# Mixer in-projection: second buffer for the rotary half-swap between ScalarE and VectorE, with the forget-gate and key half-copy steps moved in the issue order

A Trainium2 kernel in raw Bass, reviewed for correctness before it was run.

## The reference

~~~python
import math
import jax, jax.numpy as jnp
from jax import lax
import numpy as np
D_MODEL = 1024
BATCH = 1
SEQ = 512
DEPTH = 2
CHUNK = 64
HEAD_DIM = 64
ROPE_THETA = 10000.0
EPS = 1e-6
NEG = -1e30
SWA_WINDOW = 128
SWA_CHUNKS = SWA_WINDOW // CHUNK
SWA_Q_HEADS = 8
SWA_KV_HEADS = 2
SWA_GROUP = SWA_Q_HEADS // SWA_KV_HEADS
SWA_WIDTH = SWA_Q_HEADS * HEAD_DIM
SWA_KV_WIDTH = SWA_KV_HEADS * HEAD_DIM
SSM_WIDTH = 256
SSM_GROUP_CH = 16
SSM_GROUPS = SSM_WIDTH // SSM_GROUP_CH
SSM_STATE = 64
SSM_DT_MIN = 1e-3
SSM_DT_MAX = 1e-1
FOX_HEADS = 4
FOX_WIDTH = FOX_HEADS * HEAD_DIM
FOX_BLOCK = 128
MIX_WIDTH = SWA_WIDTH + SSM_WIDTH + FOX_WIDTH
D_FF = 2816
IN_SIZES = (SWA_WIDTH, SWA_KV_WIDTH, SWA_KV_WIDTH, SSM_WIDTH, FOX_WIDTH, FOX_WIDTH, FOX_WIDTH, FOX_HEADS)
IN_WIDTH = sum(IN_SIZES)
IN_SPLITS = tuple(int(s) for s in np.cumsum(IN_SIZES)[:-1])
MIX_SPLITS = (SWA_WIDTH, SWA_WIDTH + SSM_WIDTH)
kernel_name = "hymba_swa_s5_fox_macaron_trunk"
def rms_norm(x, g):
    xf = x.astype(jnp.float32)
    y = xf * lax.rsqrt(jnp.mean(xf * xf, axis=-1, keepdims=True) + EPS)
    return (y * g.astype(jnp.float32)).astype(x.dtype)
def swiglu(x, w_gate, w_up, w_down):
    return (jax.nn.silu(x @ w_gate) * (x @ w_up)) @ w_down
def rope_tables(seq):
    pos = jnp.arange(seq, dtype=jnp.float32)
    inv = ROPE_THETA ** (-jnp.arange(0, HEAD_DIM, 2, dtype=jnp.float32) / HEAD_DIM)
    ang = pos[:, None] * inv[None, :]
    return jnp.cos(ang), jnp.sin(ang)
def apply_rope(x, cos, sin):
    xf = x.astype(jnp.float32)
    x1, x2 = jnp.split(xf, 2, axis=-1)
    c = cos[None, :, None, :]
    s = sin[None, :, None, :]
    return jnp.concatenate([x1 * c - x2 * s, x2 * c + x1 * s], axis=-1).astype(x.dtype)
def shift_chunks(t, o):
    if o == 0:
        return t
    return jnp.concatenate([jnp.zeros_like(t[:, :o]), t[:, :-o]], axis=1)
def swa_sink_attention(q, k, v, sinks, cos, sin):
    bsz, seq = q.shape[0], q.shape[1]
    nc = seq // CHUNK
    q = apply_rope(q.reshape(bsz, seq, SWA_Q_HEADS, HEAD_DIM), cos, sin)
    k = apply_rope(k.reshape(bsz, seq, SWA_KV_HEADS, HEAD_DIM), cos, sin)
    q = q.reshape(bsz, nc, CHUNK, SWA_KV_HEADS, SWA_GROUP, HEAD_DIM)
    kc = k.reshape(bsz, nc, CHUNK, SWA_KV_HEADS, HEAD_DIM)
    vc = v.reshape(bsz, nc, CHUNK, SWA_KV_HEADS, HEAD_DIM)
    offsets = range(SWA_CHUNKS - 1, -1, -1)
    kb = jnp.concatenate([shift_chunks(kc, o) for o in offsets], axis=2)
    vb = jnp.concatenate([shift_chunks(vc, o) for o in offsets], axis=2)
    key_off = jnp.repeat(jnp.arange(SWA_CHUNKS - 1, -1, -1), CHUNK)
    valid = (jnp.arange(nc)[:, None] - key_off[None, :]) >= 0
    s = jnp.einsum('bnqhgd,bnkhd->bnhgqk', q, kb).astype(jnp.float32) * (HEAD_DIM ** -0.5)
    s = jnp.where(valid[None, :, None, None, None, :], s, NEG)
    sink = jnp.broadcast_to(
        sinks.astype(jnp.float32).reshape(1, 1, SWA_KV_HEADS, SWA_GROUP, 1, 1), s.shape[:-1] + (1,))
    p = jax.nn.softmax(jnp.concatenate([s, sink], axis=-1), axis=-1)[..., :-1]
    o = jnp.einsum('bnhgqk,bnkhd->bnqhgd', p.astype(vb.dtype), vb)
    return o.reshape(bsz, seq, SWA_WIDTH)
def _complex_affine_combine(e1, e2):
    a1r, a1i, b1r, b1i = e1
    a2r, a2i, b2r, b2i = e2
    ar = a2r * a1r - a2i * a1i
    ai = a2r * a1i + a2i * a1r
    br = a2r * b1r - a2i * b1i + b2r
    bi = a2r * b1i + a2i * b1r + b2i
    return (ar, ai, br, bi)
def s5_mixer(u, lam_re, lam_im, log_dt, b_re, b_im, c_re, c_im, d_skip, glu_w, glu_b):
    bsz, seq = u.shape[0], u.shape[1]
    f32 = jnp.float32
    uf = u.astype(f32).reshape(bsz, seq, SSM_GROUPS, SSM_GROUP_CH)
    lr = jnp.minimum(lam_re.astype(f32), -1e-4)
    li = lam_im.astype(f32)
    dt = jnp.exp(log_dt.astype(f32))[:, None]
    mag = jnp.exp(lr * dt)
    ab_re = mag * jnp.cos(li * dt)
    ab_im = mag * jnp.sin(li * dt)
    den = lr * lr + li * li
    nr = ab_re - 1.0
    ni = ab_im
    z_re = (nr * lr + ni * li) / den
    z_im = (ni * lr - nr * li) / den
    br, bi = b_re.astype(f32), b_im.astype(f32)
    bb_re = z_re[..., None] * br - z_im[..., None] * bi
    bb_im = z_re[..., None] * bi + z_im[..., None] * br
    bu_re = jnp.einsum('gpc,bsgc->bsgp', bb_re, uf)
    bu_im = jnp.einsum('gpc,bsgc->bsgp', bb_im, uf)
    a_re = jnp.broadcast_to(ab_re, bu_re.shape)
    a_im = jnp.broadcast_to(ab_im, bu_im.shape)
    _, _, h_re, h_im = lax.associative_scan(_complex_affine_combine, (a_re, a_im, bu_re, bu_im), axis=1)
    y = (jnp.einsum('gcp,bsgp->bsgc', c_re.astype(f32), h_re)
         - jnp.einsum('gcp,bsgp->bsgc', c_im.astype(f32), h_im))
    y = y.reshape(bsz, seq, SSM_WIDTH) + d_skip.astype(f32) * uf.reshape(bsz, seq, SSM_WIDTH)
    y = jax.nn.gelu(y)
    y = y * jax.nn.sigmoid(y @ glu_w.astype(f32) + glu_b.astype(f32))
    return y.astype(u.dtype)
def fox_attention(q, k, v, f_logit, f_bias):
    bsz, seq = q.shape[0], q.shape[1]
    nb = seq // FOX_BLOCK
    q = q.reshape(bsz, seq, FOX_HEADS, HEAD_DIM)
    k = k.reshape(bsz, seq, FOX_HEADS, HEAD_DIM)
    v = v.reshape(bsz, seq, FOX_HEADS, HEAD_DIM)
    logf = jax.nn.log_sigmoid(f_logit.astype(jnp.float32) + f_bias.astype(jnp.float32))
    cum = jnp.cumsum(logf, axis=1)
    cum_k = cum.transpose(0, 2, 1)
    qb = q.reshape(bsz, nb, FOX_BLOCK, FOX_HEADS, HEAD_DIM).transpose(1, 0, 2, 3, 4)
    cb = cum.reshape(bsz, nb, FOX_BLOCK, FOX_HEADS).transpose(1, 0, 3, 2)
    key_pos = jnp.arange(seq)
    scale = HEAD_DIM ** -0.5
    def block(args):
        q_blk, c_blk, i = args
        s = jnp.einsum('bqhd,bkhd->bhqk', q_blk, k).astype(jnp.float32) * scale
        s = s + c_blk[..., None] - cum_k[:, :, None, :]
        q_pos = i * FOX_BLOCK + jnp.arange(FOX_BLOCK)
        s = jnp.where(key_pos[None, :] <= q_pos[:, None], s, NEG)
        p = jax.nn.softmax(s, axis=-1).astype(v.dtype)
        return jnp.einsum('bhqk,bkhd->bqhd', p, v)
    out = lax.map(block, (qb, cb, jnp.arange(nb)))
    return out.transpose(1, 0, 2, 3, 4).reshape(bsz, seq, FOX_WIDTH)
def hybrid_mixer(u, w_in, swa_sinks, lam_re, lam_im, log_dt, b_re, b_im, c_re, c_im,
                 d_skip, glu_w, glu_b, fox_f_bias, mix_gain, w_out, cos, sin):
    proj = u @ w_in
    qa, ka, va, us, qc, kc, vc, fc = jnp.split(proj, IN_SPLITS, axis=-1)
    ya = swa_sink_attention(qa, ka, va, swa_sinks, cos, sin)
    yb = s5_mixer(us, lam_re, lam_im, log_dt, b_re, b_im, c_re, c_im, d_skip, glu_w, glu_b)
    yc = fox_attention(qc, kc, vc, fc, fox_f_bias)
    ga, gb, gc = jnp.split(mix_gain, MIX_SPLITS, axis=-1)
    y = jnp.concatenate([rms_norm(ya, ga), rms_norm(yb, gb), rms_norm(yc, gc)], axis=-1)
    return y @ w_out
def setup_inputs(seed: int = 0) -> dict:
    key = jax.random.key(seed)
    ks = jax.random.split(key, 24)
    f32 = jnp.float32
    def nrm(k, shape, scale):
        return jax.random.normal(k, shape, f32) * scale
    x = nrm(ks[0], (BATCH, SEQ, D_MODEL), 1.0)
    norm_gains = 1.0 + nrm(ks[1], (DEPTH, 6, D_MODEL), 0.02)
    ffn1_gate = nrm(ks[2], (DEPTH, D_MODEL, D_FF), D_MODEL ** -0.5)
    ffn1_up = nrm(ks[3], (DEPTH, D_MODEL, D_FF), D_MODEL ** -0.5)
    ffn1_down = nrm(ks[4], (DEPTH, D_FF, D_MODEL), D_FF ** -0.5)
    w_in = nrm(ks[5], (DEPTH, D_MODEL, IN_WIDTH), D_MODEL ** -0.5)
    swa_sinks = nrm(ks[6], (DEPTH, SWA_Q_HEADS), 0.5)
    ssm_lambda_re = -0.5 + nrm(ks[7], (DEPTH, SSM_GROUPS, SSM_STATE), 0.01)
    ssm_lambda_im = (math.pi * jnp.arange(SSM_STATE, dtype=f32)
                     + nrm(ks[8], (DEPTH, SSM_GROUPS, SSM_STATE), 0.01))
    ssm_log_dt = jax.random.uniform(ks[9], (DEPTH, SSM_GROUPS), f32,
                                    math.log(SSM_DT_MIN), math.log(SSM_DT_MAX))
    ssm_b_re = nrm(ks[10], (DEPTH, SSM_GROUPS, SSM_STATE, SSM_GROUP_CH), (2 * SSM_GROUP_CH) ** -0.5)
    ssm_b_im = nrm(ks[11], (DEPTH, SSM_GROUPS, SSM_STATE, SSM_GROUP_CH), (2 * SSM_GROUP_CH) ** -0.5)
    ssm_c_re = nrm(ks[12], (DEPTH, SSM_GROUPS, SSM_GROUP_CH, SSM_STATE), (2 * SSM_STATE) ** -0.5)
    ssm_c_im = nrm(ks[13], (DEPTH, SSM_GROUPS, SSM_GROUP_CH, SSM_STATE), (2 * SSM_STATE) ** -0.5)
    ssm_d = nrm(ks[14], (DEPTH, SSM_WIDTH), 1.0)
    ssm_glu_w = nrm(ks[15], (DEPTH, SSM_WIDTH, SSM_WIDTH), SSM_WIDTH ** -0.5)
    ssm_glu_b = nrm(ks[16], (DEPTH, SSM_WIDTH), 0.01)
    fox_f_bias = jax.random.uniform(ks[17], (DEPTH, FOX_HEADS), f32, 1.0, 5.0)
    mix_norm_gain = 1.0 + nrm(ks[18], (DEPTH, MIX_WIDTH), 0.02)
    w_out = nrm(ks[19], (DEPTH, MIX_WIDTH, D_MODEL), MIX_WIDTH ** -0.5)
    ffn2_gate = nrm(ks[20], (DEPTH, D_MODEL, D_FF), D_MODEL ** -0.5)
    ffn2_up = nrm(ks[21], (DEPTH, D_MODEL, D_FF), D_MODEL ** -0.5)
    ffn2_down = nrm(ks[22], (DEPTH, D_FF, D_MODEL), D_FF ** -0.5)
    return {"x": x, "norm_gains": norm_gains, "ffn1_gate": ffn1_gate, "ffn1_up": ffn1_up,
            "ffn1_down": ffn1_down, "w_in": w_in, "swa_sinks": swa_sinks,
            "ssm_lambda_re": ssm_lambda_re, "ssm_lambda_im": ssm_lambda_im, "ssm_log_dt": ssm_log_dt,
            "ssm_b_re": ssm_b_re, "ssm_b_im": ssm_b_im, "ssm_c_re": ssm_c_re, "ssm_c_im": ssm_c_im,
            "ssm_d": ssm_d, "ssm_glu_w": ssm_glu_w, "ssm_glu_b": ssm_glu_b, "fox_f_bias": fox_f_bias,
            "mix_norm_gain": mix_norm_gain, "w_out": w_out, "ffn2_gate": ffn2_gate,
            "ffn2_up": ffn2_up, "ffn2_down": ffn2_down}
def reference(x, norm_gains, ffn1_gate, ffn1_up, ffn1_down, w_in, swa_sinks,
              ssm_lambda_re, ssm_lambda_im, ssm_log_dt, ssm_b_re, ssm_b_im, ssm_c_re, ssm_c_im,
              ssm_d, ssm_glu_w, ssm_glu_b, fox_f_bias, mix_norm_gain, w_out,
              ffn2_gate, ffn2_up, ffn2_down):
    cos, sin = rope_tables(x.shape[1])
    h = x
    for l in range(DEPTH):
        g = norm_gains[l]
        h = h + 0.5 * rms_norm(swiglu(rms_norm(h, g[0]), ffn1_gate[l], ffn1_up[l], ffn1_down[l]), g[1])
        m = hybrid_mixer(rms_norm(h, g[2]), w_in[l], swa_sinks[l], ssm_lambda_re[l], ssm_lambda_im[l],
                         ssm_log_dt[l], ssm_b_re[l], ssm_b_im[l], ssm_c_re[l], ssm_c_im[l], ssm_d[l],
                         ssm_glu_w[l], ssm_glu_b[l], fox_f_bias[l], mix_norm_gain[l], w_out[l], cos, sin)
        h = h + rms_norm(m, g[3])
        h = h + 0.5 * rms_norm(swiglu(rms_norm(h, g[4]), ffn2_gate[l], ffn2_up[l], ffn2_down[l]), g[5])
    return h
_drawn_inputs = setup_inputs
def setup_inputs(seed=0):
    import zlib
    import numpy as np
    out = dict(_drawn_inputs(seed))
    spreads = {}
    factors = {'swa_sinks': 8.0,
     'ssm_lambda_re': 8.0,
     'ssm_b_re': 2.68,
     'ssm_c_re': 2.684,
     'ssm_c_im': 2.671,
     'ssm_glu_b': 8.0,
     'mix_norm_gain': 2.872}
    for name, (base, spread) in spreads.items():
        noise = np.random.default_rng([zlib.crc32(name.encode()), seed]).standard_normal(out[name].shape)
        drawn = base * np.exp(spread * noise) if base else spread * noise
        out[name] = __import__('jax').numpy.asarray(drawn.astype(out[name].dtype))
    for name, factor in factors.items():
        out[name] = (out[name] * factor).astype(out[name].dtype)
    return out
~~~

## The kernel before

This version passed the check below.

Parts that the change does not touch are left out, as marked.

~~~python
from contextlib import ExitStack
import numpy as np
import concourse.bass as bass
from concourse import mybir
F32 = mybir.dt.float32
F32R = mybir.dt.float32r
BF16 = mybir.dt.bfloat16
I32 = mybir.dt.int32
ALU = mybir.AluOpType
ACT = mybir.ActivationFunctionType
AX = mybir.AxisListType
P = 128
SEQ = 512
D_MODEL = 1024
DEPTH = 2
N_MLOAD = 2
D_FF = 2816
KD = D_MODEL // P
KF = D_FF // P
KH = KF // 2
TOK = SEQ // P
HD = 64
SWA_HEADS, FOX_HEADS = 8, 4
SWA_PAIRS, FOX_PAIRS = SWA_HEADS // 2, FOX_HEADS // 2
QA0, KA0, VA0, US0, QC0, KC0, VC0, FC0, IN_W = 0, 512, 640, 768, 1024, 1280, 1536, 1792, 1796
STATES = 64
ST = 16 * STATES // P
EPS = 1e-6
NEG = -1e30
SCALE = HD ** -0.5
LAG_N, LAG_T, LAG_PV = 2, 3, 4
PROBS = 3
CL = 8
NCH = SEQ // CL
GROUPS = 16
H_FREE = 13
STEPS = 7
STEP_UNIT = {12: 0, 18: 1, 19: 2, 20: 3, 21: 4, 22: 5, 23: 6}
S_CT, S_RESP, S_TURN = 0, 1, 3
S_IN = {2: 0, 4: 1, 5: 2, 6: 3}
POWER_AT = 12
SET_J = 8
ALL4 = (0, 1, 2, 3)
HALVED = 3
FIRST_HALF, SECOND_HALF = slice(0, SEQ // 2), slice(SEQ // 2, SEQ)
FIRST = (((3,), ALL4), ((4,), ALL4), ((5,), ALL4), ((6, 7), (0,)), ((6, 7), (1,)), ((6, 7), (2,)), ((6, 7), (3,)))
# ... lines 47 to 49 left out
X_TURN = {1: (2, 3), 5: (4,), 6: (5, 6), 7: (7,)}
P_TURN = 8
GELU_C = float(np.sqrt(2.0 / np.pi))
RAW_SLOTS, SPLIT_SLOTS = 4, 2
N_GU, N_DOWN, N_IN, N_OUT = 2 * KF, 2 * KD, 16, KD
U_GU1 = 0
U_DOWN1 = U_GU1 + N_GU
U_IN = U_DOWN1 + N_DOWN
U_OUT = U_IN + N_IN
U_GU2 = U_OUT + N_OUT
U_DOWN2 = U_GU2 + N_GU
U_LAYER = U_DOWN2 + N_DOWN
STAGE_UNIT = (U_GU1, U_IN, U_GU2)
STAGE_X = (0, 1, 3)
STAGE_GAIN = (0, 2, 4)
X_SIG, X_QA, X_ROT, X_QF = 2, 3, 4, 5
assert all(u % RAW_SLOTS == 0 for u in (U_DOWN1, U_IN, U_OUT, U_GU2, U_DOWN2, U_LAYER))
COLS = [("us0", US0), ("us1", US0 + P), ("fc", IN_W - P), ("ka", KA0), ("va", VA0),
        ("qa0", QA0), ("qa1", QA0 + P), ("qa2", QA0 + 2 * P), ("qa3", QA0 + 3 * P),
        ("vc0", VC0), ("qc0", QC0), ("kc0", KC0), ("kc1", KC0 + P), ("qc1", QC0 + P), ("vc1", VC0 + P)]
TILE = {name: m for m, (name, _) in enumerate(COLS)}
N_COLS = len(COLS)
N_AHEAD = TILE["vc0"]
# ... lines 73 to 75 left out
FC_ROWS = 2 * (P - CUM0)
CHUNK = 64
ITEM_CHUNKS = 4
GROUPS_OF_CHUNKS = SEQ // (CHUNK * ITEM_CHUNKS)
N_SWA = SWA_PAIRS * GROUPS_OF_CHUNKS
ITEMS = [("swa", j, None, g, None) for j in range(SWA_PAIRS) for g in range(GROUPS_OF_CHUNKS)]
ITEMS += [("fox", j, 2 * j + a, i, list(range(i + 1))) for j in range(FOX_HEADS // 2) for i in range(TOK) for a in range(2)]
N_ITEMS = len(ITEMS)
N_PAIRS = SWA_PAIRS + FOX_PAIRS
def units_of(m):
    return (m, 1) if m < TILE["fc"] else (m, 2) if m == TILE["fc"] else (m + 1, 1)
def bank_of(m):
    if m in IN_BANK0:
        return 0, IN_BANK0.index(m)
# ... lines 90 to 122 left out
K_ID, K_CAUSAL, K_SWA, K_COS, K_SIN = 0, 128, 256, 512, 1024
K_ALL = 1536
R_GAIN, R_MIX, R_GLUB = 0, 96, 112
R_A = 116
R_LRE, R_LIM, R_LDT = 0, 16, 32
R_B, R_C = 48, 68
# ... lines 129 to 143 left out
def build(nc, x, norm_gains, ffn1_gate, ffn1_up, ffn1_down, w_in, swa_sinks, lam_re, lam_im, log_dt,
          b_re, b_im, c_re, c_im, d_skip, glu_w, glu_b, fox_f_bias, mix_gain, w_out,
          ffn2_gate, ffn2_up, ffn2_down, const, out):
    ssm_v = nc.dram_tensor("ssm_v", (DEPTH, P, 4, SEQ), F32, kind="Internal").ap()
    ssm_c = nc.dram_tensor("ssm_c", (DEPTH, P, 4 * SEQ), F32, kind="Internal").ap()
    ssm_t = nc.dram_tensor("ssm_t", (DEPTH, P, GROUPS, P), F32, kind="Internal").ap()
    mix_u = nc.dram_tensor("mix_u", (DEPTH, 2, P, SEQ), F32, kind="Internal").ap()
    mix_y = nc.dram_tensor("mix_y", (DEPTH, 2, P, SEQ), F32, kind="Internal").ap()
    with ExitStack() as ctx:
        def sb(name, shape, dt=F32):
            return ctx.enter_context(nc.sbuf_tensor(name, shape, dt))
        def sem(name):
            return ctx.enter_context(nc.semaphore(name))
        hT = sb("hT", [P, KD, SEQ])
        with ExitStack() as alias:
            hrow = alias.enter_context(nc.sbuf_tensor("hrow", [P, KD, SEQ], F32))
        xl = sb("xl", [P, KD, SEQ], F32R)
        with ExitStack() as alias:
            yF = alias.enter_context(nc.sbuf_tensor("yF", [P, KD, SEQ], F32))
# ... lines 163 to 166 left out
        with ExitStack() as alias:
            whx = alias.enter_context(nc.sbuf_tensor("whx", [P, KD, P], F32R))
            wlx = alias.enter_context(nc.sbuf_tensor("wlx", [P, KD, P], F32R))
# ... lines 170 to 193 left out
        with ExitStack() as inside:
            Hh = inside.enter_context(nc.sbuf_tensor("Hh", [P, KF, SEQ], F32R))
            Hl = inside.enter_context(nc.sbuf_tensor("Hl", [P, KF, SEQ], F32R))
        with ExitStack() as alias:
            alias.enter_context(nc.sbuf_tensor("par_head", [P, 8, SEQ], F32))
            par = alias.enter_context(nc.sbuf_tensor("par", [P, 2, SEQ], F32))
            maskf = alias.enter_context(nc.sbuf_tensor("maskf", [P, K_COS - K_CAUSAL], F32))
            alias.enter_context(nc.sbuf_tensor("par_rest", [P, 12 * SEQ - (K_COS - K_CAUSAL)], F32))
            xrow = alias.enter_context(nc.sbuf_tensor("xrow", [P, KD, SEQ], F32))
        with ExitStack() as setup:
            def at(name, shape):
                return setup.enter_context(nc.sbuf_tensor(name, shape, F32))
# ... lines 206 to 212 left out
            with ExitStack() as over:
                bnat = over.enter_context(nc.sbuf_tensor("bnat", [P, 2, ST, 16], F32))
                bbar = over.enter_context(nc.sbuf_tensor("bbar", [P, 2, ST, 16], F32))
            cad = at("cad", [P, 2, ST, CL, 16])
            with ExitStack() as over:
                cblk = over.enter_context(nc.sbuf_tensor("cblk", [P, 2, ST, 2, 16], F32))
# ... lines 219 to 223 left out
        with ExitStack() as alias:
            whq = alias.enter_context(nc.sbuf_tensor("whq", [P, KD, P], F32R))
            wlq = alias.enter_context(nc.sbuf_tensor("wlq", [P, KD, P], F32R))
        qa = sb("qa", [P, SWA_PAIRS, SEQ])
        with ExitStack() as alias:
            vmat = alias.enter_context(nc.sbuf_tensor("vmat", [P, 2, ST, P], F32))
        with ExitStack() as alias:
            whf = alias.enter_context(nc.sbuf_tensor("whf", [P, KD, P], F32R))
            wlf = alias.enter_context(nc.sbuf_tensor("wlf", [P, KD, P], F32R))
        qf = sb("qf", [P, FOX_HEADS, SEQ])
        us = sb("us", [P, 2, SEQ])
        with ExitStack() as alias:
            yM = alias.enter_context(nc.sbuf_tensor("yM", [P, KD, SEQ], F32))
        kz = sb("kz", [P, 4, SEQ])
        with ExitStack() as alias:
            cmat = alias.enter_context(nc.sbuf_tensor("cmat", [P, 2, ST, P], F32))
# ... lines 240 to 244 left out
        with ExitStack() as alias:
            tmat = alias.enter_context(nc.sbuf_tensor("tmat", [P, GROUPS, P], F32))
        yB = sb("yB", [P, 2, SEQ])
        sb("tmat_rest", [P, 2, SEQ])
        with ExitStack() as alias:
            whr = alias.enter_context(nc.sbuf_tensor("whr", [P, KD, P], F32R))
            wlr = alias.enter_context(nc.sbuf_tensor("wlr", [P, KD, P], F32R))
# ... lines 252 to 262 left out
        ps = [ctx.enter_context(nc.psum_tensor(f"ps{b}", [P, SEQ], F32)) for b in range(8)]
        S_BANK, PT_BANK, PV_BANK, Y_BANK = (2, 3), 4, 0, (5, 7)
        VS_BANK = 2
        PV_OF = (5, 0, 5, 0, 0, 0)
        VT_BANK = (4, 6, 1)
        SET_BANK = (4, 5)
        BU_BANK, POST_BANK, PRE_BANK = (6, 7), 6, 7
        PARAM_BANK = 6
        DOWN = (4, 5)
        LAST = ((5, FIRST_HALF), (7, SECOND_HALF))
        SPIN_BANK = 4
        GLU_BANK = (5, 7)
        ROW_BANK = ((0, 1), (2, 3), (7, 4), (5, 6))
        BRANCH = ((6, 0, 3, 4 * P), (5, 4, 5, 2 * P), (7, 6, 7, 2 * P))
# ... lines 277 to 399 left out
        def _(sp):
# ... lines 401 to 406 left out
            def late_params():
# ... lines 408 to 415 left out
                sp.dma_start(maskf[:, :], const[:, K_CAUSAL:K_COS]).then_inc(s_par, 16)
            def load(n, slot, dst, src):
                sp.wait_ge(w_split, n + 1)
                sp.sem_inc(sp_gate, 1)
                sp.dma_start(dst, src).then_inc(landed[slot], 16)
            def columns(w, l, c0):
                return w[bass.ds(l, 1), :, c0].rearrange("a (k p) f -> p (a k) f", p=P)
# ... lines 423 to 442 left out
            def mixer_params(l):
                sp.wait_ge(y_used, l * (3 * KD) + KD + 2)
                sp.dma_start(view2(cosr[:, :, :]), const[:, K_COS:K_ALL]).then_inc(m_load, 16)
                sp.dma_start(gluw[:, :, :], glu_w[bass.ds(l, 1)].rearrange("a (k p) n -> p (a k) n", p=P)).then_inc(m_load, 16)
            for l in range(DEPTH):
# ... lines 448 to 473 left out
        def _(pe):
            pe.sem_inc(unit_done, SPLIT_SLOTS)
            pe.wait_ge(dve_c, 1)
            for _ in range(SPIN_START):
                pe.matmul(ps[0][:, 0:P], ones[:, :], ones[:, :], start=True, stop=True, skip_group_check=True)
# ... lines 479 to 733 left out
            def mixer(l):
# ... lines 735 to 769 left out
                def ssm_in():
                    pe.wait_ge(mat_ld, (l + 1) * 16)
                    pe.wait_ge(u_ld, (l + 1) * (16 * CL))
                    pe.wait_ge(qk_rdy, l * (1 + SWA_PAIRS) + 2)
                    for t in range(ST):
                        for h in range(2):
# ... lines 776 to 801 left out
                def scores(n):
# ... lines 803 to 807 left out
                    if kind == "swa":
# ... lines 809 to 811 left out
                        if i == 0:
                            pe.wait_ge(qk_rdy, l * (1 + SWA_PAIRS) + 2 + j)
                            pe.matmul(bank[:, 0:P], identb[:, :], maskb[:, P:2 * P], start=True, stop=False, skip_group_check=True)
                        for cc, c in chunks_of(i):
# ... lines 816 to 841 left out
                def attend(n):
# ... lines 843 to 851 left out
                    if i == 0 and pr >= 2:
                        pe.wait_ge(o_free, l * N_PAIRS + (pr if pr >= SWA_PAIRS else pr - 1))
                    pv = ps[PV_OF[pr]]
                    if kind == "swa":
# ... lines 856 to 877 left out
                def fox_sum(d):
                    pe.wait_ge(b_sq, l * KD + d + 1)
                    pe.matmul(ps[BRANCH[2][0]][:, :], ones[:, :], sq[:, d % 2, :], start=(d == 6), stop=(d == 7)).then_inc(b_mm, 1)
                def glu():
                    pe.wait_ge(y_ld, (l + 1) * 16)
                    pe.wait_ge(o_free, l * N_PAIRS + SWA_PAIRS - 1)
                    pe.wait_ge(fox_rdy, l * 4 + 2)
                    for m in range(2):
# ... lines 886 to 974 left out
        def _(act):
            act.dma_start(par[0:96, 0, 0:P], norm_gains.rearrange("l g (k p) -> (l g k) p", p=P)).then_inc(s_in, 16)
            act.wait_ge(dve_c, 2)
            act.activation(ln_t[:, :], eps_t[:, :], ACT.Copy).then_inc(act_c, 1)
            def function_set(which):
# ... lines 980 to 984 left out
            def ssm_functions():
# ... lines 986 to 988 left out
                act.activation(ssm[:, 8, :], ssm[:, 7, :], ACT.Sin).then_inc(s_act0, 1)
                act.activation(ssm[:, 9, :], ssm[:, 7, :], ACT.Sin, scale=0.5).then_inc(s_act0, 1)
                act.activation(maskb[:, :], maskf[:, :], ACT.Copy).then_inc(act_c, 1)
                act.activation(identb[:, :], ident[:, :], ACT.Copy).then_inc(act_c, 1)
# ... lines 993 to 1001 left out
            def root(total, width, r, lns, ln_count, done):
                act.activation(r, total, ACT.Ln, bias=eps_t[:, :], scale=1.0 / width).then_inc(lns, 1)
                act.wait_ge(lns, ln_count)
                act.activation(r, r, ACT.Exp, scale=-0.5).then_inc(done, 1)
            def x_half(s, d, cols_h, ready, count, done):
                l, pi = s // 3, s % 3
                act.wait_ge(ready, count)
                act.activation(xh[:, d, cols_h], hT[:, d, cols_h], ACT.Copy,
                               scale=prm[:, bass.ds(l * 48 + STAGE_GAIN[pi] * KD + d, 1)]).then_inc(done, 1)
            def square_half(s, last_unit, which):
                b, cols_h = LAST[which]
                if which:
                    act.wait_ge(unit_done, last_unit + SPLIT_SLOTS + 1)
                else:
                    act.wait_ge(d_half, s + 1)
                    act.wait_ge(y_used, s * KD + KD)
                act.activation(sq[:, 1, cols_h], ps[b][:, cols_h], ACT.Square).then_inc(sq_rdy if which else sq_h0, 1)
            def post_norm(s):
                if s + 1 == 3 * DEPTH:
# ... lines 1021 to 1032 left out
            def square_in(s, d):
                if s == 0:
                    act.wait_ge(h_new, d + 1)
                if d >= 2:
                    act.wait_ge(sq_sum, s * (KD - 1) + max(1, d - 2))
                act.activation(sq[:, d % 2, :], hT[:, d, :], ACT.Square).then_inc(psq, 1)
            def pre_norm(s):
                l, pi = s // 3, s % 3
                for d in range(HALVED if s else 0):
                    x_half(s, d, SECOND_HALF, h_new, s * KD + d + 1, x_hi)
                for d in range(HALVED, KD if s else 0):
                    act.wait_ge(h_new, s * KD + d + 1)
                    act.activation(xh[:, d, :], hT[:, d, :], ACT.Copy,
                                   scale=prm[:, bass.ds(l * 48 + STAGE_GAIN[pi] * KD + d, 1)]).then_inc(x_hi, 1)
                split_ahead(s, n_first(s))
                for d in range(KD if s else 0):
# ... lines 1049 to 1064 left out
            def square_out(dn, last_unit, bank):
                act.wait_ge(unit_done, last_unit + SPLIT_SLOTS + 1)
                act.wait_ge(y_used, dn + 1)
                act.activation(sq[:, bank % 2, :], ps[bank][:, :], ACT.Square).then_inc(sq_rdy, 1)
            def ssm_matrix(l, step):
                act.wait_ge(z_mm, l * STEPS + step + 1)
                bank = ps[SET_BANK[step % 2]]
                if step == 0:
                    for h in range(2):
                        r = slice(64 * h, 64 * h + 64)
                        act.activation(cblk[r, :, :, 1 - h, :].rearrange("p r t c -> p (r t) c"),
                                       ident[r, 0:16].unsqueeze(1).to_broadcast([64, 2 * ST, 16]), ACT.Copy,
                                       scale=0.0).then_inc(act_c, 1)
                        for ri in range(2):
                            src = bank[r, ri * 2 * P:(ri + 1) * 2 * P].rearrange("p (t g c) -> p t g c", g=2, c=16)
                            act.activation(cblk[r, ri, :, h, :], src[:, :, h, :], ACT.Copy,
                                           scale=-1.0 if ri else 1.0).then_inc(act_c, 1)
                    for ri in range(2):
                        for h in range(2):
# ... lines 1084 to 1101 left out
            def ffn(l, base_gu, base_down, f_ffn, d_base):
                def silu(fn):
                    act.wait_ge(si_v, fn * 2 + 1)
                    act.activation(sig[:, 1, :], sig[:, 0, :], ACT.Silu).then_inc(si_a, 1)
                def high(fn, b, f_slice):
                    act.wait_ge(h_full, fn + 1)
# ... lines 1108 to 1139 left out
                fn = tiles + KF - 1
                def down_pair(j, peeled, rows=()):
                    for i in range(4):
                        n = j * 4 + (l * U_LAYER + base_down + i)
                        split(n, j + (l * U_LAYER + base_down) // 4, i, down_slot(i), KH)
                        if i == 1:
                            for t in rows:
                                residual_rows(t)
                        if peeled and i == 0:
# ... lines 1149 to 1153 left out
                last = l == DEPTH - 1 and f_ffn == 1
                down_pair(0, True)
                if last:
                    down_pair(1, False, (0, 1))
                    down_pair(2, False, (2, 3))
                with act.Fori(3 if last else 1, KD // 2) as j:
                    down_pair(j, False)
                s = l * 3 + 2 * f_ffn
                if s + 1 < 3 * DEPTH:
                    for i in range(n_first(s + 1)):
                        split_ahead(s + 1, i)
                    square_half(s, l * U_LAYER + base_down + N_DOWN - 1, 0)
                else:
                    square_out(l * (3 * KD) + d_base + KD - 1, l * U_LAYER + base_down + N_DOWN - 1, DOWN[1])
            def mixer(l):
                base = l * U_LAYER + U_IN
                def swap(m, r):
                    act.wait_ge(unit_done, base + units_of(m)[0] + SPLIT_SLOTS + 1)
                    if r:
                        act.wait_ge(qk_rdy, l * (1 + SWA_PAIRS) + r)
                    for q in range(4):
                        o = 32 * (q ^ 1)
                        act.activation(sig[o:o + 32, 1, :], ps[bank_of(m)[0]][32 * q:32 * q + 32, :],
                                       ACT.Copy).then_inc(swp if q == 3 else act_c, 1)
                def other_halves():
                    act.wait_ge(qk_rdy, l * (1 + SWA_PAIRS) + 1)
                    for a in range(2):
                        act.activation(kz[64 * a:64 * a + 64, 1, :], kz[64 - 64 * a:128 - 64 * a, 0, :],
                                       ACT.Copy).then_inc(k_other, 1)
                def values(v):
                    act.wait_ge(vt_mm, l * 3 + v + 1)
                    dst = va[:, :, :] if v == 0 else vc[:, v - 1, :, :]
                    act.activation(view2(dst), ps[VT_BANK[v]][:, :], ACT.Copy).then_inc(v_rdy, 1)
                    if v == 0:
                        act.wait_ge(vs_mm, l + 1)
                        act.activation(kz[:, 2, 0:(TOK - 1) * P], ps[VS_BANK][:, 0:(TOK - 1) * P], ACT.Copy).then_inc(vs_rdy, 1)
                def forget():
                    r = slice(CUM0, P)
                    act.wait_ge(f_x, l + 1)
                    act.activation(full[r, 0, :], full[r, 1, :], ACT.Abs, bias=fbias[r, bass.ds(l, 1)]).then_inc(f_e, 1)
                    act.wait_ge(f_e, l * 2 + 1)
                    act.activation(full[r, 0, :], full[r, 0, :], ACT.Exp, scale=-1.0).then_inc(f_e, 1)
                    act.wait_ge(f_e, l * 2 + 2)
                    act.activation(full[r, 0, :], full[r, 0, :], ACT.Ln, bias=ones[r, 0:1]).then_inc(f_ln, 1)
                rotated = 0
                for u in range(5, N_AHEAD + 3):
                    if u > 6:
                        split_unit(base + u, in_slot(u))
                    m = u - 3
                    if m > TILE["fc"] and COLS[m][0][:2] in ("ka", "qa"):
                        swap(m, rotated)
                        rotated += 1
                        if rotated == 2:
                            other_halves()
                    if m == TILE["fc"] + 3:
                        forget()
                    if m == TILE["va"] + 3:
                        values(0)
                def exps(n):
                    kind, j, h, i, keys = ITEMS[n]
                    act.wait_ge(s_max, l * N_ITEMS + n + 1)
                    b = n % PROBS
                    if kind == "swa":
                        for cc, _ in chunks_of(i):
                            act.activation(prob[:, b, cc * P:(cc + 1) * P], ps[S_BANK[n % 2]][:, cc * P:(cc + 1) * P], ACT.Exp,
                                           bias=stat[:, b, cc:cc + 1], accum_out=stat[:, b, 4 + cc:5 + cc]).then_inc(act_c, 1)
                        act.activation(stat[:, b, 8:12], stat[:, b, 0:4], ACT.Exp, bias=sinks[:, l, j:j + 1]).then_inc(s_exp, 1)
                    else:
                        nk = len(keys) * P
                        act.activation(prob[:, b, 0:nk], ps[S_BANK[n % 2]][:, 0:nk], ACT.Exp,
                                       bias=stat[:, b, 0:1], accum_out=stat[:, b, 2:3]).then_inc(s_exp, 1)
                def turned(n):
                    kind, j, h, i, keys = ITEMS[n]
                    g = l * N_ITEMS + n
# ... lines 1228 to 1232 left out
                def pair_out(pr):
                    act.wait_ge(pv_mm, l * N_ITEMS + last_item(pr))
                    dst = qa[:, pr, :] if pr < SWA_PAIRS else qf[:, 2 * (pr - SWA_PAIRS), :]
                    act.activation(dst, ps[PV_OF[pr]][:, :], ACT.Copy).then_inc(o_free, 1)
                def square(d):
                    if d < 4:
# ... lines 1239 to 1246 left out
                    if d >= 2:
                        act.wait_ge(b_add, l * 4 + min(d, 6) - (1 if d < 4 else 2) - (d == 3))
                    act.activation(sq[:, d % 2, :], src, ACT.Square).then_inc(b_sq, 1)
                def sigmoid_of(z, c, done):
                    act.activation(z, z, ACT.Exp, scale=-c).then_inc(gl_a, 1)
                    act.wait_ge(gl_a, done + 1)
                    act.activation(z, z, ACT.Ln, bias=ones[:, 0:1]).then_inc(gl_a, 1)
                    act.wait_ge(gl_a, done + 2)
                    act.activation(z, z, ACT.Exp, scale=-1.0).then_inc(gl_a, 1)
                def gate_step(m, step):
                    z, done = gst[:, m, :], l * 12 + 6
                    if step == 0:
                        act.wait_ge(gl_lg, l * 2 + m + 1)
                        act.activation(z, z, ACT.Exp, scale=-1.0).then_inc(gl_a, 1)
                    elif step == 1:
                        act.wait_ge(gl_a, done + (1, 3)[m])
                        act.activation(z, z, ACT.Ln, bias=ones[:, 0:1]).then_inc(gl_a, 1)
                    else:
                        act.wait_ge(gl_a, done + (2, 5)[m])
                        act.activation(z, z, ACT.Exp, scale=-1.0).then_inc(gl_a, 1)
                def branch_root(b):
                    bank, _, _, width = BRANCH[b]
# ... lines 1269 to 1283 left out
                for s in range(N_ITEMS + LAG_PV):
# ... lines 1285 to 1300 left out
                    if s - 1 in GELU_AT:
                        T = GELU_AT.index(s - 1)
# ... lines 1303 to 1328 left out
            def x_start(k):
                act.wait_ge(s_xt, k + 1)
                act.activation(xh[:, k, :], ps[4 + k % 4][:, :], ACT.Copy, scale=prm[:, k:k + 1]).then_inc(x_hi, 1)
            act.wait_ge(prm_rdy, 1)
            for pair in range(2):
# ... lines 1334 to 1357 left out
        def _(dve):
            V = nc.vector
            steps = [0]
            def link(ins):
                steps[0] += 1
                ins.then_inc(dve_c, 1)
                dve.wait_ge(dve_c, steps[0])
            dve.sem_inc(w_split, RAW_SLOTS)
            dve.sem_inc(gu_free, 2)
            dve.sem_inc(y_used, 2)
            dve.sem_inc(proj_free[0], 1)
            dve.sem_inc(proj_free[1], 1)
            V.memset(ones[:, :], 1.0).then_inc(dve_c, 1)
            V.memset(eps_t[:, :], EPS).then_inc(dve_c, 1)
            steps[0] += 2
            dve.wait_ge(s_set2, 1)
# ... lines 1374 to 1394 left out
            def ssm_angles():
# ... lines 1396 to 1406 left out
                PI = float(np.nextafter(np.float32(np.pi), np.float32(0)))
# ... lines 1408 to 1437 left out
            def pre_sum(s, d0=0, d1=KD):
                for d in range(d0, d1):
                    dve.wait_ge(psq, s * KD + d + 1)
                    if d == 1:
                        V.tensor_tensor(acc[:, :], sq[:, 0, :], sq[:, 1, :], ALU.add).then_inc(sq_sum, 1)
                    elif d:
                        dve.wait_ge(sq_sum, s * (KD - 1) + d - 1)
                        V.tensor_tensor(acc[:, :], acc[:, :], sq[:, d % 2, :], ALU.add).then_inc(sq_sum, 1)
            def out_last(l, dn, y, d, half, bank, which):
                dve.wait_ge(sq_rdy, dn + 1)
# ... lines 1448 to 1451 left out
            def out_tile(l, dn, y, d, half, bank, which, first):
# ... lines 1453 to 1455 left out
                if first:
                    V.tensor_copy(acc[:, :], sq[:, bank % 2, :]).then_inc(y_used, 1)
                else:
                    dve.wait_ge(y_used, dn + 2)
                    V.tensor_tensor(acc[:, :], acc[:, :], sq[:, bank % 2, :], ALU.add).then_inc(y_used, 1)
            def out_half(s, y, half, gain, which):
                b, cols_h = LAST[which]
# ... lines 1463 to 1502 left out
            def ffn(l, base_gu, base_down, f_ffn, d_base, post_gain):
                def silu(fn, b, between, late=None):
                    V.tensor_tensor(sig[:, 0, :], ps[2 * b][:, :], rstd[:, :], ALU.mult).then_inc(si_v, 1)
                    between()
                    dve.wait_ge(si_a, fn + 1)
                    V.tensor_tensor(sig[:, 1, :], sig[:, 1, :], rstd[:, :], ALU.mult).then_inc(si_v, 1)
                    if late is not None:
                        late()
                def times_up(fn, fb, b, n_up):
                    dve.wait_ge(unit_done, n_up + SPLIT_SLOTS + 1)
                    dve.wait_ge(si_v, fn * 2 + 2)
                    V.tensor_tensor(full[:, fb, :], ps[2 * b + 1][:, :], sig[:, 1, :], ALU.mult).then_inc(h_full, 1)
                    dve.wait_ge(h_full, fn + 1)
                    dve.sem_inc(gu_free, 1)
# ... lines 1517 to 1608 left out
                else:
                    out_last(l, l * (3 * KD) + d_base + KD - 1, yF[:, KD - 1, :], KD - 1, 0.5, DOWN[1], post_gain)
            def mixer(l):
                base = l * U_LAYER + U_IN
                mlink = link
                def complete(m):
                    u0, nu = units_of(m)
                    dve.wait_ge(unit_done, base + u0 + nu - 1 + SPLIT_SLOTS + 1)
                def free(m, done=None, count=0):
                    if bank_of(m)[1] is not None:
                        if done is not None:
                            dve.wait_ge(done, count)
                        dve.sem_inc(proj_free[bank_of(m)[0]], 1)
                def rotate(m, r, scale, outs):
                    dve.wait_ge(swp, l * (1 + SWA_PAIRS) + r + 1)
                    mlink(V.scalar_tensor_tensor(sig[:, 0, :], ps[bank_of(m)[0]][:, :], scale, cosr[:, 0, :],
                                                 ALU.mult, ALU.mult))
                    free(m)
                    mlink(V.scalar_tensor_tensor(sig[:, 1, :], sig[:, 1, :], scale, cosr[:, 1, :], ALU.mult, ALU.mult))
                    for dst, rows in outs[:-1]:
                        V.tensor_tensor(dst, sig[rows, 0, :], sig[rows, 1, :], ALU.add).then_inc(dve_c, 1)
                        steps[0] += 1
                    dst, rows = outs[-1]
                    V.tensor_tensor(dst, sig[rows, 0, :], sig[rows, 1, :], ALU.add).then_inc(qk_rdy, 1)
                def ssm_input(m):
                    complete(m)
                    V.tensor_tensor(us[:, m, :].rearrange("p (j c) -> p c j", j=CL),
                                    ps[bank_of(m)[0]][:, :].rearrange("p (c j) -> p c j", j=CL),
                                    rstd[:, :].rearrange("p (c j) -> p c j", j=CL), ALU.mult).then_inc(us_rdy, 1)
                    free(m, us_rdy, l * 2 + m + 1)
                def value_columns(m, v):
                    complete(m)
                    if v:
                        dve.wait_ge(vt_mm, l * 3 + v)
                        dve.wait_ge(vs_mm, l + 1)
                    V.tensor_tensor(vT[:, :], ps[bank_of(m)[0]][:, :], rstd[:, :], ALU.mult).then_inc(vt_rdy, 1)
                    free(m, vt_rdy, l * 3 + v + 1)
                def fox_tile(m, order):
                    complete(m)
                    name = COLS[m][0]
                    dst, scale = (qf, SCALE) if name[0] == "q" else (kf, 1.0)
                    if name == "kc0":
                        dve.wait_ge(o_mm, l + 1)
                        dve.wait_ge(sy_mm, l + 1)
                    for a in range(2):
                        rows = slice(HD * a, HD * a + HD)
                        V.scalar_tensor_tensor(dst[0:HD, 2 * int(name[2]) + a, :], ps[bank_of(m)[0]][rows, :], scale,
                                               rstd[rows, :], ALU.mult, ALU.mult).then_inc(fox_rdy if a else dve_c, 1)
                    steps[0] += 1
                    free(m, fox_rdy, l * 4 + order + 1)
                def forget(m):
                    complete(m)
                    r, bank = slice(CUM0, P), ps[bank_of(m)[0]]
                    mlink(V.tensor_tensor(full[r, 1, :], bank[0:FC_ROWS // 2, :], rstd[0:FC_ROWS // 2, :], ALU.mult))
                    mlink(V.tensor_tensor(full[r, 0, :], bank[FC_ROWS // 2:FC_ROWS, :], rstd[FC_ROWS // 2:FC_ROWS, :], ALU.mult))
                    mlink(V.tensor_tensor(full[r, 1, :], full[r, 1, :], full[r, 0, :], ALU.add))
                    free(m)
# ... lines 1666 to 1676 left out
                def ssm_turn():
                    dve.wait_ge(bu_mm, l + 1)
                    C, S = (rotc[:, ri, :, :].rearrange("p t c -> p (t c)") for ri in range(2))
# ... lines 1680 to 1736 left out
                for i in range(2):
                    mlink(V.tensor_tensor(cosr[:, i, :], cosr[:, i, :], rstd[:, :], ALU.mult))
                rotated = 0
                for u in range(5, N_AHEAD + 3):
                    if u > 7:
                        low_unit(base + u, in_slot(u))
                    m = u - 3
                    name = COLS[m][0] if m >= TILE["fc"] else ""
                    if u == 5:
                        low_unit(base + 7, in_slot(7))
                    if name == "fc":
                        forget(m)
                    elif name == "ka":
                        rotate(m, rotated, 1.0, [(kz[:, 0, :], slice(0, P))])
                        rotated += 1
                    elif name[:2] == "qa":
                        rotate(m, rotated, SCALE, [(qa[:, int(name[2]), :], slice(0, P))])
                        rotated += 1
                    elif name == "va":
                        value_columns(m, 0)
                    if m == TILE["fc"] + 4:
                        forget_sum()
                    if u == TURN_AHEAD:
                        ssm_turn()
                    if u == TURN_AHEAD + 1:
                        ssm_scan()
                for s_ in range(N_ITEMS + LAG_N):
                    if s_ < N_ITEMS:
                        maxes(s_)
                    if s_ >= LAG_N:
                        norms(s_ - LAG_N)
                    if s_ in DONE_AT:
                        m = DONE_AT[s_]
                        if COLS[m][0][0] == "v":
                            value_columns(m, 1 + int(COLS[m][0][2]))
                        else:
                            fox_tile(m, [n_ for n_, _ in COLS if n_[:2] in ("kc", "qc")].index(COLS[m][0]))
                    if s_ in LOW_AT:
                        u = units_of(LOW_AT[s_])[0]
                        low_unit(base + u, in_slot(u))
                    if s_ in GELU_AT:
                        T = GELU_AT.index(s_)
                        y, (a2, z) = u8[:, 8 * T:8 * T + 8, :].rearrange("p g c -> p (g c)"), gelu_tiles[T]
                        dve.wait_ge(y0_rdy, l * 2 + 2)
                        mlink(V.tensor_tensor(a2, y, y, ALU.mult))
                        mlink(V.tensor_scalar(a2, a2, 0.044715, 1.0, ALU.mult, ALU.add))
                        mlink(V.tensor_tensor(z, a2, y, ALU.mult))
                        V.tensor_scalar(z, z, -25.0, None, ALU.max).then_inc(gl_v, 1)
                    if s_ - 2 in GELU_AT:
                        T = GELU_AT.index(s_ - 2)
# ... lines 1787 to 1801 left out
                    if s_ in ADD_AT:
                        d = ADD_AT[s_]
                        dve.wait_ge(b_sq, l * KD + d + 1)
                        if d in (1, 5):
                            if d == 5:
                                dve.wait_ge(b_mm, l * 4 + 1)
                            V.tensor_tensor(acc[:, :], sq[:, 0, :], sq[:, 1, :], ALU.add).then_inc(b_add, 1)
                        else:
                            dve.wait_ge(b_add, l * 4 + d - 1)
                            V.tensor_tensor(acc[:, :], acc[:, :], sq[:, d % 2, :], ALU.add).then_inc(b_add, 1)
                    if s_ in XLO_AT:
                        x_tile_low(XLO_AT[s_])
# ... lines 1814 to 1881 left out
        def _(pool):
            G = nc.gpsimd
# ... lines 1884 to 2014 left out
            for l in range(DEPTH):
# ... lines 2016 to 2030 left out
                C, S = (rotc[:, ri, :, :].rearrange("p t c -> p (t c)") for ri in range(2))
# ... lines 2032 to 2054 left out
EXP_LN_SET, SILU_SET = 6, 18
SPIN_START = 4
SPIN_X = (3, 7)
SPLIT_BEHIND = {0: (4, 5), 4: (6,), 5: (7,)}
OUT_SPLIT_AT = {13: 0, 18: 1, 22: 2, 23: 3}
OUT_AT = {20: (0,), 21: (1,), 22: (2,), 23: (3,), 25: (4,), 26: (5,)}
SPIN_HOLE = 8
SUM_AT_K = (3, 2)
PAD = 196
SQUARE_AT = {6: 0, 8: 1, 10: 2, 12: 3, 17: 4, 18: 5, 21: 6}
ADD_AT = {9: 1, 11: 2, 13: 3, 20: 5}
SUM_AT = {14: 0, 21: 1}
ROOT_AT = {15: 0, 22: 1}
FOX_SUM_AT = 23
GELU_AT = (4, 5)
GLU_AT = 12
GATE_STEPS = {1: ((0, 0),), 2: ((0, 1), (1, 0)), 3: ((0, 2), (1, 1)), 4: ((1, 2),)}
LOW_AT = {2: 11, 4: 12, 7: 13, 10: 14}
PART_AT = {0: (9, 0, 2), 2: (10, 0, 2), 4: (11, 0, 2), 7: (12, 0, 2), 8: (12, 2, 4), 10: (13, 0, 2), 11: (13, 2, 4),
           13: (14, 0, 1), 15: (14, 1, 2), 16: (14, 2, 3), 17: (14, 3, 4)}
PART_BEHIND = {0: (9, 2, 4), 2: (10, 2, 4), 5: (11, 2, 4)}
DONE_AT = {1: 9, 3: 10, 6: 11, 9: 12, 12: 13, 18: 14}
VALUES_AT = (None, 3, 19)
SSM_IN_AHEAD, TURN_AHEAD, SSM_OUT_AT = 7, 10, 3
XHI_AT = {18: 0, 19: 1, 20: 2, 21: 3, 23: 4, 24: 5}
XLO_AT = {19: 0, 20: 1, 21: 2, 22: 3, 24: 4, 25: 5}
_INS = ["x", "norm_gains", "ffn1_gate", "ffn1_up", "ffn1_down", "w_in", "swa_sinks", "ssm_lambda_re",
        "ssm_lambda_im", "ssm_log_dt", "ssm_b_re", "ssm_b_im", "ssm_c_re", "ssm_c_im", "ssm_d", "ssm_glu_w",
        "ssm_glu_b", "fox_f_bias", "mix_norm_gain", "w_out", "ffn2_gate", "ffn2_up", "ffn2_down"]
def kernel(**inputs):
# ... lines 2085 to 2088 left out
    for name in _INS:
        a = np.ascontiguousarray(inputs[name])
        arrays[f"in_{name}"] = a
        args.append(nc.dram_tensor(f"in_{name}", a.shape, mybir.dt.from_np(a.dtype), kind="ExternalInput").ap())
    arrays["const"] = constants()
    args.append(nc.dram_tensor("const", (P, K_ALL), F32, kind="ExternalInput").ap())
    args.append(nc.dram_tensor("out", (1, SEQ, D_MODEL), F32, kind="ExternalOutput").ap())
# ... lines 2096 to 2099 left out
~~~

## The change

The rotary step of the key tile and the four query tiles has ScalarE write a half-swapped copy that VectorE then multiplies and adds. The copy now alternates between `sig[:, 1, :]` and the idle `sq[:, 1, :]`, so ScalarE can prepare tile r while VectorE still works on tile r-1. ScalarE therefore waits one rotation less on `qk_rdy`. `forget()` moves ahead of the first query swap, `forget_sum()` moves one tile earlier, and `other_halves()` moves one swap later, so that neither engine stalls on the other.

~~~diff
--- before.py
+++ after.py
@@ -1168,13 +1168,13 @@
             def mixer(l):
                 base = l * U_LAYER + U_IN
                 def swap(m, r):
                     act.wait_ge(unit_done, base + units_of(m)[0] + SPLIT_SLOTS + 1)
-                    if r:
-                        act.wait_ge(qk_rdy, l * (1 + SWA_PAIRS) + r)
+                    if r > 1:
+                        act.wait_ge(qk_rdy, l * (1 + SWA_PAIRS) + r - 1)
                     for q in range(4):
                         o = 32 * (q ^ 1)
-                        act.activation(sig[o:o + 32, 1, :], ps[bank_of(m)[0]][32 * q:32 * q + 32, :],
+                        act.activation((sig, sq)[r % 2][o:o + 32, 1, :], ps[bank_of(m)[0]][32 * q:32 * q + 32, :],
                                        ACT.Copy).then_inc(swp if q == 3 else act_c, 1)
                 def other_halves():
                     act.wait_ge(qk_rdy, l * (1 + SWA_PAIRS) + 1)
                     for a in range(2):
@@ -1199,15 +1199,15 @@
                 for u in range(5, N_AHEAD + 3):
                     if u > 6:
                         split_unit(base + u, in_slot(u))
                     m = u - 3
+                    if m == TILE["fc"] + 3:
+                        forget()
                     if m > TILE["fc"] and COLS[m][0][:2] in ("ka", "qa"):
                         swap(m, rotated)
                         rotated += 1
-                        if rotated == 2:
+                        if rotated == 3:
                             other_halves()
-                    if m == TILE["fc"] + 3:
-                        forget()
                     if m == TILE["va"] + 3:
                         values(0)
                 def exps(n):
                     kind, j, h, i, keys = ITEMS[n]
@@ -1623,14 +1623,15 @@
                     dve.wait_ge(swp, l * (1 + SWA_PAIRS) + r + 1)
                     mlink(V.scalar_tensor_tensor(sig[:, 0, :], ps[bank_of(m)[0]][:, :], scale, cosr[:, 0, :],
                                                  ALU.mult, ALU.mult))
                     free(m)
-                    mlink(V.scalar_tensor_tensor(sig[:, 1, :], sig[:, 1, :], scale, cosr[:, 1, :], ALU.mult, ALU.mult))
+                    other = (sig, sq)[r % 2]
+                    mlink(V.scalar_tensor_tensor(other[:, 1, :], other[:, 1, :], scale, cosr[:, 1, :], ALU.mult, ALU.mult))
                     for dst, rows in outs[:-1]:
-                        V.tensor_tensor(dst, sig[rows, 0, :], sig[rows, 1, :], ALU.add).then_inc(dve_c, 1)
+                        V.tensor_tensor(dst, sig[rows, 0, :], other[rows, 1, :], ALU.add).then_inc(dve_c, 1)
                         steps[0] += 1
                     dst, rows = outs[-1]
-                    V.tensor_tensor(dst, sig[rows, 0, :], sig[rows, 1, :], ALU.add).then_inc(qk_rdy, 1)
+                    V.tensor_tensor(dst, sig[rows, 0, :], other[rows, 1, :], ALU.add).then_inc(qk_rdy, 1)
                 def ssm_input(m):
                     complete(m)
                     V.tensor_tensor(us[:, m, :].rearrange("p (j c) -> p c j", j=CL),
                                     ps[bank_of(m)[0]][:, :].rearrange("p (c j) -> p c j", j=CL),
@@ -1753,9 +1754,9 @@
                         rotate(m, rotated, SCALE, [(qa[:, int(name[2]), :], slice(0, P))])
                         rotated += 1
                     elif name == "va":
                         value_columns(m, 0)
-                    if m == TILE["fc"] + 4:
+                    if m == TILE["fc"] + 3:
                         forget_sum()
                     if u == TURN_AHEAD:
                         ssm_turn()
                     if u == TURN_AHEAD + 1:
~~~

## The check

The check is the build for the chip, then a run in the instruction-level simulator with its race detector on. The run must end, and the outputs must be finite and agree with the reference within bounds. The ways it can end:

A. it passes
B. a data race: two accesses to the same memory (SBUF, PSUM or DRAM) that nothing orders, a PSUM bank conflict among them
C. a semaphore race: a wait that different increments can meet, or an increment or clear that is not ordered with a wait and can change what the wait sees
D. deadlock or hang: instructions wait on each other for ever, whether the build finds the cycle, the simulator stops, or the run times out
E. NaN or inf turns up in an output or on the way
F. wrong values: finite, but they differ from the reference by more than the check allows
G. a read of memory that was never written or still holds another tile's data, or an access out of bounds
H. the build refuses the kernel: no space, an operand or instruction that the hardware rules do not allow, or a check of the builder such as low-precision accumulation
I. the chip stops the program with an error

## The review, before the run

Trip order. `TILE["fc"]` is 2 and `N_AHEAD` is 9, so u runs from 5 to 11 and m from 2 to 8.
- ScalarE: swap(3,0) at u=6; forget then swap(5,1) at u=8; swap(6,2) then other_halves at u=9; swap(7,3) then values(0) at u=10; swap(8,4) at u=11.
- VectorE: forget at u=5; rotate 0 at u=6; value_columns at u=7; rotate 1 then forget_sum at u=8; rotate 2 at u=9; rotate 3 then ssm_turn at u=10; rotate 4 at u=11.

Swap buffers. r = 0, 2, 4 use `sig[:, 1, :]`, and r = 1, 3 use `sq[:, 1, :]`. Swap r waits for `qk_rdy >= 5l + r - 1`, which means rotations 0 to r-2 are complete. The previous user of the same buffer is r-2, so the count is exact for r = 2, 3 and 4. Both sides select with `(sig, sq)[r % 2]`, and `rotated` advances identically on both engines. `swp` may now run one ahead, but VectorE waits with `wait_ge` and ScalarE is the only incrementer.

`sq[:, 1, :]` before r=1. The last earlier use is the pre-norm square of d=7, which VectorE reads in `pre_sum`. Swap 1 has no `qk_rdy` wait, but `forget()` now precedes it and waits `f_x >= l + 1`. That increment should come from the VectorE forget, which multiplies by `rstd`; `rstd` needs the finished sum. The pre-norm root on ScalarE gives the same order.

`sq[:, 1, :]` after r=3. The next visible writer is `square(1)` at step 8 of the item loop, which has no `b_add` wait. By then `exps` has waited on `s_max` of items past 4. Scores of item 4 waited `qk_rdy >= 5l + 4`, so rotation 3 is complete.

Aliases. `X_SIG` lies over `sig` and perhaps a neighbour. `sig` is already overwritten once unit 4 is done, whereas the swaps write `sq` only after unit 6. If `sq` shares that slot, it is freed in time.

PSUM. Swap m and rotate m-1 may now overlap, but they read different banks. If a bank is shared, PE's write of the later tile needs `proj_free`, which VectorE increments after its linked read. `ssm_in` still waits `qk_rdy >= 5l + 2`, which covers the swap reads too.

Deadlock. ScalarE's `forget` at u=8 needs VectorE's u=5, which needs `low_unit(base + 7)`, split by ScalarE at u=7. `forget_sum` needs `f_ln`, issued before swap 1. `other_halves` needs rotation 0, already awaited by swap 2. No cycle appears, provided PE uses `k_other` only for the scores.

`forget_sum` one tile earlier. It runs behind unit 6 instead of unit 7. Its body is not shown. If it wrote only to `full`, nothing changes. If it wrote into `qf`, which lies under `vmat`, it could meet `ssm_in`. The cumulative sum enters on both the query and the key side, and `kf` is not free until `o_mm` and `sy_mm`, so `full` is the likely target.

Least trusted: `sig[:, 0, :]`, which stays single. Previously ScalarE's wait on rotation r-1 also ordered its final add, a read of `sig[:, 0, :]`, before the first multiply of rotation r, which writes it. That chain is gone. Between rotations 1 and 2 `forget_sum` probably links, and between 3 and 4 `ssm_turn` does. Between 2 and 3 only `low_unit` stands, and between 0 and 1 there may be only a `vt_rdy` wait. What remains is a write after a read on one in-order engine. The Trainium skill's VectorE page measures stale data for read-after-write, and those pairs all keep `mlink`. A detector that demanded a semaphore here too would report a race.

Numerics and layout: same operations, rows and scales. `sq` is indexed like `sig` and appears to be fp32. The add's two inputs start at the same partition.

A 0.72, B 0.19, C 0.01, D 0.03, E 0.01, F 0.02, G 0.01, H 0.01, I 0.00

Forecast: A

## The result

The version failed with a data race.

~~~text
RaceCondition: Single-core race (core 0)
WRITE(sig) without proper synchronization with prior op READ(sig) which is DVE instruction #281, but this WRITE is only synchronized with DVE instructions through #280.
Prior Instruction I-11072 : DVE TensorTensor wait:S[vector_step]>=31 out=[dt.float32@kz_set:[[2048, 128], [1, 512]]] in=[dt.float32@sig_set:[[1024, 128], [1, 512]], dt.float32@sig_set+512:[[1024, 128], [1, 512]]] op=AluOpType.add  update:S[rotated_tile_ready]++1
Current Instruction I-11078 : DVE TensorScalarPtr wait:S[swapped_halves_ready]>=2 out=[dt.float32@sig_set:[[1024, 128], [1, 512]]] in=[dt.float32@ps6_set:[[512, 128], [1, 512]], 0.125, dt.float32@cosr_set:[[1024, 128], [1, 512]]] op0=AluOpType.mult reverse0=False op1=AluOpType.mult reverse1=False apply_transpose=False is_tensor_scalar_addr=False is_scalar_tensor_tensor=True is_tensor_tensor_scan=False negate_second_output=False  update:S[vector_step]++1
~~~

## The repair

A later version passed the same check. Against the failing version:

~~~diff
--- before.py
+++ after.py
@@ -1615,18 +1615,20 @@
                     u0, nu = units_of(m)
                     dve.wait_ge(unit_done, base + u0 + nu - 1 + SPLIT_SLOTS + 1)
                 def free(m, done=None, count=0):
                     if bank_of(m)[1] is not None:
                         if done is not None:
                             dve.wait_ge(done, count)
                         dve.sem_inc(proj_free[bank_of(m)[0]], 1)
                 def rotate(m, r, scale, outs):
                     dve.wait_ge(swp, l * (1 + SWA_PAIRS) + r + 1)
+                    if r:
+                        dve.wait_ge(qk_rdy, l * (1 + SWA_PAIRS) + r)
                     mlink(V.scalar_tensor_tensor(sig[:, 0, :], ps[bank_of(m)[0]][:, :], scale, cosr[:, 0, :],
                                                  ALU.mult, ALU.mult))
                     free(m)
                     other = (sig, sq)[r % 2]
                     mlink(V.scalar_tensor_tensor(other[:, 1, :], other[:, 1, :], scale, cosr[:, 1, :], ALU.mult, ALU.mult))
                     for dst, rows in outs[:-1]:
                         V.tensor_tensor(dst, sig[rows, 0, :], other[rows, 1, :], ALU.add).then_inc(dve_c, 1)
                         steps[0] += 1
                     dst, rows = outs[-1]
~~~

## Why

**The two instructions.** Both run on VectorE and both belong to `rotate`.
- The prior one writes `kz_set`, reads `sig_set` and `sig_set+512`, and increments `rotated_tile_ready`. It is the final add of rotation 0, `V.tensor_tensor(dst, sig[rows, 0, :], other[rows, 1, :], ALU.add).then_inc(qk_rdy, 1)`, with `sig` as the buffer for r = 0.
- The current one multiplies by 0.125, which is `SCALE` (64 ** -0.5), waits for `swapped_halves_ready` at 2, and writes `sig_set`. The wait is `l * (1 + SWA_PAIRS) + r + 1`, so 2 means l = 0, r = 1. It is the first multiply of rotation 1, into `sig[:, 0, :]`.

The pair is a write after a read on one engine.

**What ordered them before.** The order went through ScalarE. Swap 1 ran `act.wait_ge(qk_rdy, l * (1 + SWA_PAIRS) + r)`, so it waited for `qk_rdy` at 1, the increment of rotation 0's add. It then incremented `swp`, and `rotate` waits for `swp` at 2 before its first multiply. The wait had two jobs. It kept swap 1 from overwriting `sig[:, 1, :]`, and it carried the end of rotation 0's reads back to VectorE.

**What the change removed.** `sq` took over the first job for odd r, and the wait was loosened to `if r > 1:` with `+ r - 1`. Swap 1 now has no `qk_rdy` wait. `forget()` ahead of it waits for `f_x` at l + 1. The increment of `f_x` is not printed, but it should belong to VectorE's `forget(m)`, which runs in trip u = 5 while rotation 0 runs in trip u = 6, so that wait should say nothing of rotation 0. `sig[:, 0, :]` was not doubled: every rotation still writes it first and reads it last.

The add itself is not linked on VectorE, since it increments `qk_rdy`, and nothing shown on VectorE before rotation 1 waited for that. VectorE's knowledge stopped at the link before the add, `vector_step` at 31. This fits the message: the read is #281, and the write is synchronized only through #280. Nothing between the two rotations, `value_columns` in trip u = 7 included, closed the gap for the checker.

**Other trips.** The same chain is one rotation short for r = 2, 3 and 4: swap r now proves only rotations 0 to r - 2. Whether the code between those rotations supplied an order is not settled: the message names only this pair, and parts of that code are left out.

**The repair.** Two lines in `rotate` do all of it: `if r:` and `dve.wait_ge(qk_rdy, l * (1 + SWA_PAIRS) + r)`. Each layer has five rotations, hence five increments. The count 5l + r therefore means that the adds of rotations 0 to r - 1 of this layer have completed. For l = 0, r = 1 it is 1, the increment of #281.

The wait supplies the missing order directly, so it is a cure. VectorE waits for its own earlier add, and ScalarE may still swap one tile ahead, so the overlap remains.

**What stays.** The repair leaves the change itself in place: the alternation of `sig` and `sq`, the loosened `swap` count, and the moves of `forget()`, `forget_sum()` and `other_halves()`. The repaired version passed with all of them.

## On a chip

Nothing shown proves harm on a chip. The Trainium skill's VectorE page describes a pipeline drain between operations, adds that an operation that is not held starts earlier, and reports its stale-data measurements for a read that follows a write. This pair is a write after a read, and `value_columns` issues another VectorE operation between the two, so it may be only the checker that objects.

## The review in hindsight

The review named the cause and forecast another letter. Its "Least trusted" paragraph says that the wait on rotation r-1 used to order the final add's read of `sig[:, 0, :]` before the next rotation's first write, and that "That chain is gone."

The step that went wrong is the weight. The next point, "What remains is a write after a read on one in-order engine", is true, and the review added that a detector that demanded a semaphore there "would report a race". The forecast still bet that the detector accepts program order on one engine. The VectorE page's measurements concern stale data on silicon. The check asks whether anything orders two accesses.

The code gave a warning. `link` makes VectorE wait on its own `dve_c` after each linked instruction, and the passing version had a semaphore path for this very pair through `qk_rdy` and `swp`.

The review also left the gap between rotations 0 and 1 as "may be only a `vt_rdy` wait". `free` waits only if `bank_of(m)[1] is not None`, so that order was conditional and could not be counted on. With the chain known to be gone and one gap known to hold only `low_unit`, B deserved far more than 0.19.

The rest of the change held up in the check: the repaired version keeps the `sq` reuse, the swap counts and the reordering, and it passed.

## What to carry to other kernels

When a wait is loosened because a buffer was doubled, list every buffer the old wait protected, including those it ordered only through another engine. A scratch area that stays single still needs the order that the old count gave, and the wait can move to the engine that reuses it. This race detector demands a wait or an explicit drain between two VectorE instructions even for a write after a read, so program order does not close such a pair.
